# A change to a kernel

A Trainium2 kernel in raw Bass. Each change is traced through the code before it is run; then its result is given, and at the end why.

## The inputs

From the reference program:

~~~python
D_MODEL = 1024
BATCH = 1
SEQ = 512
DEPTH = 1
DEC_BATCH = 8
DEC_SEQ = 8
PAST_LEN = 2048
PAGE_SIZE = 128
M_HEADS = 4
M_HEAD_DIM = 128
M_WIDTH = M_HEADS * M_HEAD_DIM
M_CHUNK = 64
CONV_WIDTH = 4
QK_WIDTH = 2 * M_WIDTH
A_HEADS = 4
A_HEAD_DIM = 128
A_GROUP_WIDTH = A_HEADS * A_HEAD_DIM
WINDOWS = (128, 512, 2048)
DILATIONS = (1, 4, 16)
N_GROUPS = 3
A_OUT_WIDTH = A_GROUP_WIDTH
IN_SPLITS = (QK_WIDTH, M_WIDTH, M_WIDTH, M_HEADS, M_HEADS) + (A_GROUP_WIDTH,) * (3 * N_GROUPS) + (D_MODEL, D_MODEL)
D_IN = sum(IN_SPLITS)
P_HEADS = 8
P_QDIM = 256
P_HALF = P_QDIM // 2
P_NKEYS = 128
P_EXPERTS = P_NKEYS * P_NKEYS
P_TOPK = 16
P_TOKEN_BLOCK = 256
RMS_EPS = 1e-6
kernel_name = 'hybrid_mlstm_dilated_attn_peer_step'
~~~

The reference program's inputs, by name, type and shape:

~~~text
x_prompt: float32 [1, 512, 1024]
x_sample: float32 [8, 8, 1024]
cache_win0_kv: float32 [1, 8, 128, 2, 4, 128]
cache_win1_kv: float32 [1, 8, 512, 2, 4, 128]
cache_win2_kv: float32 [1, 8, 2048, 2, 4, 128]
state_mlstm_C: float32 [1, 8, 4, 128, 128]
state_mlstm_n: float32 [1, 8, 4, 128]
state_mlstm_m: float32 [1, 8, 4]
state_conv: float32 [1, 8, 3, 1024]
c_prompt: float32 [1, 1024]
c_sample: float32 [8, 1024]
w_ada: float32 [1, 1024, 6144]
b_ada: float32 [1, 6144]
g_pre1: float32 [1, 1024]
g_post1: float32 [1, 1024]
g_pre2: float32 [1, 1024]
g_post2: float32 [1, 1024]
w_in: float32 [1, 1024, 8712]
conv_w: float32 [1, 4, 1024]
conv_b: float32 [1, 1024]
b_igate: float32 [1, 4]
b_fgate: float32 [1, 4]
mh_norm_g: float32 [1, 512]
w_a: float32 [1, 512, 1024]
w_b: float32 [1, 512, 1024]
w_out: float32 [1, 1024, 1024]
peer_wq: float32 [1, 1024, 2048]
peer_k1: float32 [1, 128, 128]
peer_k2: float32 [1, 128, 128]
peer_u: float32 [1, 16384, 1024]
peer_v: float32 [1, 16384, 1024]
~~~

## The kernel

This version passes the check below. Parts that the changes do not touch are left out, as marked.

~~~python
from contextlib import ExitStack
import numpy as np
import concourse.bass as bass
from concourse import mybir
F32 = mybir.dt.float32
U32 = mybir.dt.uint32
ALU = mybir.AluOpType
ACT = mybir.ActivationFunctionType
AX = mybir.AxisListType.X
P = 128
D = 1024
KD = D // P
SEQ = 512
PT = SEQ // P
NS, LS = 8, 8
TS = NS * LS
T = SEQ + TS
TH = T // 2
H = 4
G = 3
WINDOWS = (128, 512, 2048)
DILATIONS = (1, 4, 16)
RES = (1, 4, 8)
CW = 4
PH = 8
TOPK = 16
NKEYS = 128
SLOTS = PH * TOPK
EPS = 1e-6
SCALE = float(P) ** -0.5
# ... lines 31 to 36 stand in the diff
    return P if i < PT else TS
def heads_of(i):
    return PH if i < PT else PH // 2
def tile_cols(i):
    return slice(i * P, i * P + tile_rows(i))
# ... lines 42 to 46 left out
def constants():
# ... lines 48 to 55 left out
    for q in range(2):
        own = q * 4 + (row // LS) % 4
        at = row % LS
# ... lines 59 to 86 left out
def broadcast_mid(ap, n, at):
    dims = [list(x) for x in ap.ap]
    return bass.AP(ap.tensor, ap.offset, dims[:at] + [[0, n]] + dims[at:])
# ... lines 90 to 95 left out
def roll_pieces(d):
    out = []
    for g in range(G):
        w, n = WINDOWS[g], max(1, WINDOWS[g] // 256)
        size = (w - LS) * D // n
        for s in range(NS):
            for c in range(n):
                at = c * size
# ... lines 104 to 106 left out
class Chain:
    def __init__(self, eng, sem):
        self.eng, self.sem, self.n = eng, sem, 0
    def step(self, ins):
        self.n += 1
        ins.then_inc(self.sem, 1)
        self.eng.wait_ge(self.sem, self.n)
def modulated_input(nc, k, d, n, held):
# ... lines 115 to 117 left out
    with ExitStack() as ctx:
        sb = lambda n, s, dt=F32: ctx.enter_context(nc.sbuf_tensor(n, s, dt))
# ... lines 120 to 126 left out
        ms = sb("ada_ms", [P, NCH])
        rt = sb("ada_rt", [P, NCH])
        ready = [k.sem(f"ada_w_ready{r}") for r in range(len(ORDER))]
        s_c, s_pad, s_silu, s_mm, s_part, s_fold, s_mod, s_chain, s_ident, s_const, s_x, s_sq, s_ms, s_rt, s_xn, s_tr, s_ev, s_in, s_shift = (
            k.sem("ada_" + name) for name in ("c", "pad", "silu", "mm", "part", "fold", "mod", "chain", "ident", "const", "x",
                                              "sq", "ms", "rt", "xn", "turned", "taken", "input", "shift"))
        ps = k.ps
# ... lines 134 to 262 left out
class LateModulation:
    CHUNKS = 4 * D // CHUNK
    FIRST = 2 * D // CHUNK
    SLOTS = 1
    BANK = 7
    def __init__(self, nc, k, d, ctx):
        sb = lambda n, s: ctx.enter_context(nc.sbuf_tensor(n, s, F32, side="right"))
# ... lines 270 to 272 left out
        self.rows = sb("late_rows", [P, D])
        self.ready = [k.sem(f"late_w_ready{r}") for r in range(self.SLOTS)]
        self.s_mm, self.s_in, self.s_taken, self.s_rows, self.s_out = (
            k.sem("late_" + n) for n in ("mm", "in", "taken", "rows", "out"))
# ... lines 277 to 296 left out
        rows, gain = self.rows, self.gain
# ... lines 298 to 308 left out
    def store(self, sp):
        sp.wait_ge(self.s_rows, 3)
        for j in range(4):
            dst = self.d["rows"].rearrange("n a (w j x) -> n (a w) j x", w=2, j=4)[:, :, j, :]
            sp.dma_start(dst, self.rows[32 * j:32 * j + NC, :].rearrange("n (w x) -> n w x", x=P)).then_inc(self.s_out, 16)
        sp.wait_ge(self.s_out, 64)
def weight_ring(nc, k, name, ctx, slots, side=None):
    ring = Shared()
    ring.w = ctx.enter_context(nc.sbuf_tensor(name + "_ring", [P, slots, KD, CHUNK], F32, side=side))
# ... lines 318 to 320 left out
def project(nc, k, name, rhsT, jobs, early=None, late=None, masks=None, samples=None):
    units = []
    for n, (kind, _, _) in enumerate(jobs):
# ... lines 324 to 327 left out
    with ExitStack() as ctx:
        held = early or weight_ring(nc, k, name, ctx, NR)
        wring, ready, slots = held.w, held.ready, held.slots
        s_mm, s_ev, s_half, s_whole = (k.sem(f"{name}_{n}") for n in ("mm", "taken", "half", "whole"))
        folded = [u for u, (n, j) in enumerate(units) if jobs[n][0] == "token" and j == PT]
        ps = k.ps
        with nc.Block() as block:
            @block.gpsimd
            def _(pool):
                for u in range(len(units)):
                    if k.rolls:
                        pool.wait_ge(s_mm, u + 1)
                        dst, src = k.rolls.pop()
# ... lines 341 to 358 left out
            def _(pe):
                for u, (n, j) in enumerate(units):
# ... lines 361 to 373 left out
                    for c in range(KD):
                        on = dict(start=c == 0, stop=c == KD - 1)
# ... lines 376 to 420 left out
        def take(act, j, r, res, g=g):
# ... lines 422 to 424 left out
class Masks:
    def __init__(self, nc, k, d, ctx):
        self.d = d
        self.tile = ctx.enter_context(nc.sbuf_tensor("pa_masks", [P, G, SEQ], F32))
        self.loaded = k.sem("pa_masks")
# ... lines 430 to 433 left out
class MlstmProjections:
    SLOTS = 2
    BANK = 6
    WIDE = CHUNK // 2
    def __init__(self, nc, k, d, m, ctx):
        self.k, self.m = k, m
        self.ring = ctx.enter_context(nc.sbuf_tensor("mp_ring", [P, self.SLOTS, KD, self.WIDE], F32))
        self.ready = [k.sem(f"mp_w_ready{r}") for r in range(self.SLOTS)]
        self.s_mm, self.s_taken = k.sem("mp_mm"), k.sem("mp_taken")
        self.weights = d["w_mlstm"]
        self.loads = 6
        self.pieces, self.last = [], []
# ... lines 446 to 449 left out
    def load(self, sp, loads):
        for n in loads:
            if n >= self.SLOTS:
                sp.wait_ge(self.s_mm, self.last[n - self.SLOTS])
            sp.dma_start(self.ring[:, n % self.SLOTS], self.weights[n]).then_inc(self.ready[n % self.SLOTS], 16)
    def product(self, pe, count):
        for u in range(self.done_pe, self.done_pe + count):
# ... lines 457 to 461 left out
            w, hT, bank = self.ring[:, n % self.SLOTS], self.k.hT, self.BANK + u % 2
            for c in range(KD):
                on = dict(start=c == 0, stop=c == KD - 1)
# ... lines 465 to 471 left out
    def take(self, act, count):
        m = self.m
        for u in range(self.done_act, self.done_act + count):
            n, j = self.pieces[u]
            res = self.k.ps[:, self.BANK + u % 2, :]
            act.wait_ge(self.s_mm, u + 1)
            if n < 4:
                b = 2 * n + j // 2
                if j % 2 == 0:
                    ins = act.activation(m.raw[:, b, CW - 1:CW - 1 + TH], res[:, 0:TH], ACT.Copy)
                else:
                    act.activation(m.raw[:, b, CW - 1 + TH:CW - 1 + SEQ], res[:, 0:SEQ - TH], ACT.Copy)
# ... lines 484 to 491 stand in the diff
    steps = [(i, h) for i in range(PT) for h in range(H)]
    N = len(steps)
    with ExitStack() as ctx:
        sb = lambda n, s, dt=F32: ctx.enter_context(nc.sbuf_tensor(n, s, dt))
# ... lines 496 to 499 left out
        den = sb("pa_den", [P, N])
        rden = sb("pa_rden", [P, N])
        s_s, s_max, s_exp, s_norm, s_t, s_te, s_pv, s_o, s_chain, s_kv = (
            k.sem("pa_" + n) for n in ("scores", "max", "exp", "norm", "turned", "turned_taken", "pv",
                                       "out", "chain", "kv"))
        ps = k.ps
# ... lines 506 to 509 left out
        with nc.Block() as block:
            @block.sync
            def _(sp):
                mp.load(sp, range(mp.SLOTS))
                for g in range(G):
                    mp.load(sp, range(mp.SLOTS + g, mp.SLOTS + g + 1))
                    sp.dma_start(d["kT_p"][g], a.qk[:, (2 * g + 1) * H:(2 * g + 2) * H, :]).then_inc(s_kv, 16)
# ... lines 517 to 520 left out
            def _(pool):
                for s in range(N):
                    pool.wait_ge(s_t, s + 1)
                    for _ in range(min(3 if s else 4, len(k.rolls))):
                        dst, src = k.rolls.pop()
                        pool.dma_start(dst, src).then_inc(k.s_roll, 16)
# ... lines 527 to 601 left out
class SampleAttention:
# ... lines 603 to 607 left out
    SR = 3
    QUADS = 2
    AQ = NS // QUADS
    QT = AQ * LS
    OLD, NEW = G * P, G * TS
# ... lines 613 to 616 left out
        sb = lambda n, s: ctx.enter_context(nc.sbuf_tensor(n, s, F32))
# ... lines 618 to 625 left out
        self.mx, self.nb, self.den, self.rden = (sb("sa_" + n, [P, self.QUADS]) for n in ("mx", "nb", "den", "rden"))
# ... lines 627 to 633 left out
    def load(self, sp, jobs):
        d, ring = self.d, self.ring
        for n in jobs:
# ... lines 637 to 643 left out
            else:
                for g in sorted({g for g, _ in units}):
                    mine = [(u, r) for u, (g_, r) in enumerate(units) if g_ == g]
                    at, first, many = mine[0][0], mine[0][1], len(mine)
                    dst = ring[:, n % self.SR, at * H * P:(at + many) * H * P].rearrange("p (r n) -> p r n", r=many)
# ... lines 649 to 653 left out
    def places(self, n, g):
        QT = self.QT
        o = [u[0] for u in self.ALL].index(g) * H * QT + QT - LS
        step = H * QT + 1
# ... lines 658 to 680 left out
    def zeros(self, pe, bank, first, n):
        for h in range(H):
            pe.matmul(self.k.ps[h * self.QT:(h + 1) * self.QT, bank, first:first + n], self.spread[:, 0, self.NW * self.QT:],
                      self.k.hT[:, 0, 0:n], start=True, stop=False, skip_group_check=True)
# ... lines 685 to 697 left out
    def product(self, pe, n):
        ps, QT = self.k.ps, self.QT
# ... lines 700 to 703 left out
        for part, units in enumerate(self.UNITS):
# ... lines 705 to 707 left out
            for u, (g, r) in enumerate(units):
                last = s % self.AQ == self.AQ - 1 and r == RES[g] - 1 and (v == 0 or g == G - 1)
                for h in range(H):
                    rows = slice(h * QT, (h + 1) * QT)
                    o = ps[rows, self.OUT, q * P:(q + 1) * P] if v else ps[rows, self.SCORES + q, g * P:(g + 1) * P]
                    at = (w + 1) * QT - (s % self.AQ + 1) * LS
# ... lines 714 to 719 left out
        smask, ps, sc, OLD, NEW = self.smask, self.k.ps, self.sc, self.OLD, self.NEW
# ... lines 721 to 740 left out
    def turn(self, pe):
        OLD, sc, ident = self.OLD, self.sc, self.k.ident
# ... lines 743 to 748 left out
    def take_new(self, act):
        ps, pN = self.k.ps, self.pN
# ... lines 751 to 753 left out
        act.activation(self.pT[:].rearrange("p a n -> p (a n)"),
                       ps[:, self.TURNED:self.TURNED + 2, :].rearrange("p b n -> p (b n)")[:, 0:self.QUADS * G * P],
                       ACT.Copy).then_inc(self.s_taken, 1)
# ... lines 757 to 766 left out
    def take_sums(self, act):
        act.wait_ge(self.s_used, 2 * NS * self.PARTS)
        act.activation(self.sc[:, 0, 0:self.QUADS * P], self.k.ps[:, self.OUT, 0:self.QUADS * P],
                       ACT.Copy).then_inc(self.s_taken, 1)
# ... lines 771 to 783 left out
    def store_new(self, sp):
        k, d = self.k, self.d
        for g in range(G):
            sp.dma_start(d["kT_s"][g], k.qkS[:, (2 * g + 1) * H:(2 * g + 2) * H, :]).then_inc(self.s_out, 16)
        sp.dma_start(d["v_s"], k.vS[0:TS]).then_inc(self.s_out, 16)
    def stored(self, sp):
        sp.wait_ge(self.s_out, 16 * (G + 1))
A_, W_, E_, X_ = range(4)
GATES = ((1, 0), (1, 1), (0, 0), (0, 1))
CG_LOADS = NS * SampleAttention.PARTS
def conv_and_gates(nc, k, d, m, sa):
    RAWS = NS * (CW - 1 + LS)
    with ExitStack() as ctx:
        sb = lambda n, s, dt=F32: ctx.enter_context(nc.sbuf_tensor(n, s, dt))
# ... lines 798 to 804 left out
        carry = sb("cg_carry", [H, T])
        restart = sb("cg_restart", [H, T])
        ig, fg, lf, e, bb = (placed(nc, "cg_" + n, [H, T], k.keep + 4 * T * j)
                             for j, n in enumerate(("ig", "fg", "lf", "e", "b")))
        mt = carry
        WIDE = CHUNK // 2
        ow = placed(nc, "cg_ow", [P, KD, WIDE], k.keep + 4 * T * 5)
        s_wg, ow_ready, s_om, s_ot = k.sem("cg_wg_ready"), k.sem("cg_ow_ready"), k.sem("cg_o_mm"), k.sem("cg_o_taken")
        mprev = sb("cg_mprev", [H, PT + NS])
        mlast = sb("cg_mlast", [H, PT + NS])
# ... lines 815 to 822 stand in the diff
            @block.sync
            def _(sp):
                sp.dma_start(wg[:], d["w_gates"]).then_inc(s_wg, 16)
                for dst, src in ((state[:], "stateT"), (cw[:], "conv_w"), (gb[:], "b_gates")):
                    sp.dma_start(dst, d[src]).then_inc(s_in, 16)
                sp.dma_start(ow[:], d["w_mlstm"][6]).then_inc(ow_ready, 16)
                for dst, src in ((m0[:], "m0"), (carry[:], "c_carry"), (restart[:], "c_restart")):
                    sp.dma_start(dst, d[src]).then_inc(s_in, 16)
                sa.load(sp, range(sa.SR))
                for dst, src in ((m.tri[:], "c_tri"), (m.stri[:], "c_stri"), (m.mhg[:], "mh_norm_g")):
                    sp.dma_start(dst, d[src]).then_inc(m.s_const, 16)
# ... lines 834 to 838 left out
                sp.dma_start(d["conv_p"], newp[:]).then_inc(s_out, 16)
                sp.dma_start(d["conv_s"], news[:]).then_inc(s_out, 16)
                sa.load(sp, range(4 * sa.PARTS, 6 * sa.PARTS))
                sp.wait_ge(s_mn, 2)
                sp.dma_start(d["m_new"], m.new[:]).then_inc(m.s_new, 16)
                sa.load(sp, range(6 * sa.PARTS, CG_LOADS))
                sp.wait_ge(s_out, 32)
# ... lines 846 to 852 stand in the diff
                ins.then_inc(s_sc, 1)
                pool.wait_ge(s_sc, 1)
            @block.tensor
            def _(pe):
# ... lines 857 to 875 left out
                for n in range(4):
                    sa.product(pe, n)
# ... lines 878 to 889 stand in the diff
                mm.then_inc(s_tr, 1)
                for n in range(5, NS - 1):
# ... lines 892 to 896 left out
            def _(act):
                chain = Chain(act, s_one)
                act.wait_ge(s_gm, 1)
                act.wait_ge(s_in, 6 * 16)
# ... lines 901 to 906 left out
                def output_gates(us):
                    for u in us:
# ... lines 909 to 911 left out
                        act.activation(m.o[0:r, j, o:o + WIDE], ps[0:r, 1 + u % 3, 0:WIDE], ACT.Copy).then_inc(s_ot, 1)
# ... lines 913 to 916 left out
                gate_rows(0, ig).then_inc(s_f, 1)
                def silu(b):
                    act.wait_ge(s_cv, b + 1)
                    act.activation(m.qk[:, b, :], m.qk[:, b, :], ACT.Silu).then_inc(s_silu, 1)
# ... lines 921 to 925 left out
                silu(2)
                silu(3)
# ... lines 928 to 934 stand in the diff
                output_gates(range(6, 7))
                silu(5)
# ... lines 937 to 941 left out
            def _(dve):
# ... lines 943 to 945 left out
                dve.wait_ge(s_in, 6 * 16)
# ... lines 947 to 969 left out
                def gate_rows():
# ... lines 971 to 975 left out
                    first = lambda t: t[:, SEQ:T].rearrange("h (s l) -> h s l", s=NS)[:, :, 0]
                    dve.tensor_copy(e[:], ig[:])
                    chain.step(dve.tensor_tensor(mprev[:, PT:], first(lf), m0[:], ALU.add))
                    chain.step(dve.tensor_tensor(first(e), first(e), mprev[:, PT:], ALU.max))
                    chain.step(dve.tensor_tensor(fg[:], lf[:], restart[:], ALU.add))
                    chain.step(dve.tensor_tensor_scan(mt[:], fg[:], e[:], 0.0, ALU.add, ALU.max))
                    mtp, mts = rows(mt)
                    bp, bs = rows(bb)
# ... lines 984 to 987 left out
                    chain.step(dve.tensor_tensor(m.M[:], mt[:], bb[:], ALU.subtract))
# ... lines 989 to 1003 stand in the diff
                convolution(0)
# ... lines 1005 to 1023 left out
class Merge:
# ... lines 1025 to 1028 left out
    def __init__(self, nc, k, d, o, ctx):
        self.k, self.d, self.o = k, d, o
        self.sig = ctx.enter_context(nc.sbuf_tensor("mg_sig", [P, 2, GROUPED], F32))
        self.s_gate, self.s_branch, self.s_sig, self.s_taken, self.s_add = (
            k.sem("mg_" + n) for n in ("gate", "branch", "sigmoid", "taken", "add"))
# ... lines 1034 to 1061 left out
    def take(self, dve, t):
# ... lines 1063 to 1065 left out
        dst = merged[:, b, :] if t < KD else sig
        dve.tensor_tensor(dst, self.k.ps[:, self.BRANCH, self.COLS], sig, ALU.mult).then_inc(self.s_taken, 1)
# ... lines 1068 to 1070 left out
def mlstm_and_merge(nc, k, d, m, sa, o):
    LAST = NCH - 1
    before_sums = lambda c: 2 * c - 1
    after_sums = lambda c: 2 * c
# ... lines 1075 to 1090 stand in the diff
        ms = sb("ml_ms", [P, H])
        rt = sb("ml_rt", [P, H])
        qm = placed(nc, "ml_qm", [P, H, NS * (TS + LS)], m.at_rows)
        vm = placed(nc, "ml_vm", [TS, H, NS, P], m.at_qk)
        mg = Merge(nc, k, d, o, ctx)
        s_in, s_pre, s_e, s_w, s_s, s_mid, s_iw, s_h1, s_ms, s_rt, s_hn, s_tr, s_tt, s_c, s_vm, s_su, s_sc, s_dec, s_z, s_qm, s_out, s_chain = (
            k.sem("ml_" + n) for n in ("in", "pre", "expo", "w", "s", "mid", "inter", "sum", "ms", "root", "h", "turned",
                                       "turned_taken", "state", "vmask", "seq_update", "seq_state", "decayed", "zero",
                                       "qmask", "out", "chain"))
# ... lines 1100 to 1110 stand in the diff
                mg.load(sp, 1)
                cache(NS)
# ... lines 1113 to 1121 left out
                sp.wait_ge(sa.s_used, 2 * NS * sa.PARTS)
                for n in range(2):
# ... lines 1124 to 1147 stand in the diff
                ins.then_inc(s_qm, 1)
# ... lines 1149 to 1162 stand in the diff
                    r, cols = tile_rows(c), tile_cols(c)
                    if c >= 1:
                        pe.wait_ge(s_c, c)
                        pe.wait_ge(s_iw, c)
                        pe.wait_ge(s_h1, c)
                    for h in range(H):
                        o = h * P
                        pe.transpose(ps[0:r, 0, o:o + P], m.qk[:, H + h, cols], k.ident[:])
                        pe.matmul(ps[0:r, 1, o:o + r], k.sel[:, o:o + r], m.M[:, cols], start=True, stop=True)
                        mm = pe.matmul(ps[0:r, 2, o:o + r], m.qk[:, H + h, cols], m.qk[:, h, cols],
                                       start=True, stop=True)
                    mm.then_inc(s_pre, 1)
                def sums(c):
# ... lines 1176 to 1206 stand in the diff
                    pe.wait_ge(s_hn, c + 1)
# ... lines 1208 to 1214 stand in the diff
                        pe.wait_ge(s_sc, h)
                    vh = vm[:, h].rearrange("p s n -> p (s n)")
                    for half in range(2):
                        mm = pe.matmul(ps[:, UPDATE[h][half], :], kw[0:TS, h, :], vh[:, half * CHUNK:(half + 1) * CHUNK],
# ... lines 1219 to 1240 left out
                pe.wait_ge(s_h1, NCH)
# ... lines 1242 to 1255 left out
            def _(act):
# ... lines 1257 to 1259 left out
                for c in range(NCH):
                    r, cols = tile_rows(c), tile_cols(c)
                    act.wait_ge(s_e, c + 1)
                    for h in range(H):
                        ins = act.activation(w[0:r, h, 0:r], w[0:r, h, 0:r], ACT.Exp, bias=m.cols[0:r, c, A_, h:h + 1])
# ... lines 1265 to 1268 left out
                        mg.sigmoid(act, before_sums(c))
                    if c == LAST:
# ... lines 1271 to 1277 stand in the diff
                    if c == LAST:
                        sa.take_out(act)
                        mg.sigmoid(act, TAIL)
                    act.wait_ge(s_ms, c + 1)
                    act.activation(rt[0:r], ms[0:r], ACT.Sqrt).then_inc(s_rt, 1)
                    act.wait_ge(s_tr, c + 1)
                    act.wait_ge(m.s_const, 48)
                    for h in range(H):
                        ins = act.activation(k.hmT[:, h, cols], ps[:, 4, h * P:h * P + r], ACT.Copy,
# ... lines 1287 to 1291 left out
            def _(dve):
# ... lines 1293 to 1296 left out
                for c in range(NCH):
# ... lines 1298 to 1300 left out
                    dve.tensor_tensor(w[0:r, :, 0:r], broadcast_mid(mask, H, 1), by_head(1, r)[:, :, 0:r],
                                      ALU.subtract).then_inc(s_e, 1)
                    for h in range(H):
                        dve.tensor_scalar(kw[0:r, h, :], by_head(0, r)[:, h, :], m.cols[0:r, c, X_, h:h + 1], None,
                                          ALU.mult)
                    dve.wait_ge(s_w, c + 1)
                    dve.tensor_tensor(sT[0:r, :, 0:r], w[0:r, :, 0:r], by_head(2, r)[:, :, 0:r],
# ... lines 1308 to 1311 left out
                    elif c < LAST:
                        sa.lay(dve, NS + 2 * c)
# ... lines 1314 to 1344 stand in the diff
                    mg.take(dve, after_sums(c))
                    if c == LAST:
# ... lines 1347 to 1364 stand in the diff
                    mg.take(dve, TAIL + 1 + h)
                for t in range(TAIL + 1 + H, mg.UNITS):
                    mg.take(dve, t)
GROUP = 2
GROUPED = GROUP * P
REST = T - GROUPED
# ... lines 1371 to 1374 left out
QUERY_BANK, SCORE_BANK, SUM_BANK, SIDE_BANK = 0, 1, 2, 6
# ... lines 1376 to 1393 left out
    u, step = divmod(g - SIDE_FIRST, 3)
    return (u + SIDE_EARLY, step) if 0 <= u < 2 * KD - SIDE_EARLY and step < 2 else None
def side_product(g):
    b, step = divmod(g - SIDE_FIRST - 3 * (2 * KD - SIDE_EARLY), 2)
    return b if 0 <= b < KD and step == 0 else None
def side_tile(g):
    i, step = divmod(g - SIDE_FIRST - 3 * (2 * KD - SIDE_EARLY) - 2 * KD, 14)
    return (i + GROUP, step) if 0 <= i < NCH - GROUP else None
RING = 10
BATCH = 2
# ... lines 1404 to 1407 left out
WIDE = RING + 2
# ... lines 1409 to 1415 left out
def output_and_experts(nc, k, d, e, front):
    with ExitStack() as ctx:
        sb = lambda n, s, dt=F32: ctx.enter_context(nc.sbuf_tensor(n, s, dt))
        ring, gate2, fy = e.ring, e.gf[:, 0:2], e.gf[:, 2]
        ss = sb("op_ss", [P, 2, NCH, 2])
        ms = sb("op_ms", [P, 2, NCH])
        rt = sb("op_rt", [P, 2, NCH])
        rs = sb("op_rs", [P, 2, NCH])
        s_mm, s_sq, s_ms, s_rt, s_y1, s_x1, s_h2, s_tr, s_tt = (
            k.sem("op_" + n) for n in ("mm", "square", "ms", "root", "taken", "x1", "h2", "turned", "turned_taken"))
# ... lines 1426 to 1453 left out
        arrived = [k.sem(f"pr_row{r}") for r in range(WIDE)]
        s_keys, s_in, s_q, s_qt, s_sc, s_sct, s_nt, s_ex, s_idx, s_dot, s_gel, s_dg, s_v, s_cf, s_fsq, s_fms, s_frt, s_ft, s_y, s_out, s_chain, s_act = (
            k.sem("pr_" + n) for n in ("keys", "in", "query", "query_taken", "scores", "scores_taken", "top", "exp",
# ... lines 1457 to 1461 left out
        ps = k.ps
# ... lines 1463 to 1470 left out
        with nc.Block() as block:
# ... lines 1472 to 1547 left out
            def _(pe):
                def query(r, piece):
                    cols = query_span(r, piece)
# ... lines 1551 to 1808 left out
            def _(dve):
# ... lines 1810 to 1860 left out
                def finish(i):
                    r, kind, bank = tile_rows(i), int(i == PT), SUM_BANK + 2 * (i % GROUP)
# ... lines 1863 to 1879 left out
                def trunk_of(i):
                    r, rows, bank = tile_rows(i), front.rows_s if i == PT else front.rows_p, 2 * i if i < GROUP else SIDE_BANK
# ... lines 1882 to 1884 left out
                    for n in range(2):
                        cols = slice(n * CHUNK, (n + 1) * CHUNK)
# ... lines 1887 to 1896 left out
                def input_of(i):
                    r, rows = tile_rows(i), front.rows_s if i == PT else front.rows_p
# ... lines 1899 to 1904 left out
                def rest_merged(u):
                    dst = side_sig[1] if u % 2 else front.rest[:, u // 2, :]
                    dve.wait_ge(s_sig, u + 1)
                    dve.wait_ge(s_branch, u + 1)
                    dve.tensor_tensor(dst, ps[:, SIDE_BANK + 1, 0:REST], side_sig[u % 2], ALU.mult).then_inc(s_taken, 1)
# ... lines 1910 to 1956 left out
def build(nc, d):
    with ExitStack() as ctx:
        sb = lambda n, s, dt=F32, c=ctx: c.enter_context(nc.sbuf_tensor(n, s, dt))
# ... lines 1960 to 1965 left out
        k.sem = early_sem
        k.ps = ctx.enter_context(nc.psum_tensor("ps", [P, 8, 512], F32))
        k.ident = sb("ident", [P, P])
# ... lines 1969 to 1979 left out
        with ExitStack() as att, ExitStack() as beside:
# ... lines 1981 to 1988 left out
            with ExitStack() as pa:
                a = Shared()
                a.qk = sb("a_qk", [P, 2 * G * H, SEQ], F32, pa)
# ... lines 1992 to 1997 left out
                o.unit = ctx.enter_context(nc.sbuf_tensor("side_unit", [P, 2, KD + H, P], F32, side="right"))
                o.merged = ctx.enter_context(nc.sbuf_tensor("merged", [P, KD, GROUPED], F32, side="right"))
# ... lines 2000 to 2006 stand in the diff
            nc.clear_and_free_semaphores(k.early)
            nc.all_engine_barrier()
            k.sem = lambda n: ctx.enter_context(nc.semaphore(n))
# ... lines 2010 to 2012 left out
            o.s_w = [k.sem(f"op_w{n}") for n in range(2)]
            o.unit_ready = [k.sem(f"side_unit_ready{u}") for u in range(2)]
            ls = lambda n, s: att.enter_context(nc.sbuf_tensor(n, s, F32))
# ... lines 2016 to 2023 stand in the diff
            conv_and_gates(nc, k, d, m, sa)
            raws.close()
# ... lines 2026 to 2031 left out
        e.wq_ready = k.sem("pr_wq_ready")
        e.first = trunk[:, 0:4, 0:GROUPED]
# ... lines 2034 to 2041 left out
        o.s_xr = [k.sem(f"op_x{i}") for i in range(GROUP, NCH)]
        o.s_r, o.s_x, o.s_rs = k.sem("op_rows"), k.sem("op_x"), k.sem("op_sample_rows")
        output_and_experts(nc, k, d, e, o)
def kernel(**inputs):
# ... lines 2046 to 2048 left out
    W = H * P
    w_in = a["w_in"][0]
    at = np.cumsum([0, 2 * W, W, W, H, H] + [W] * (3 * G) + [D, D]).tolist()
# ... lines 2052 to 2060 left out
    ins = {
# ... lines 2062 to 2070 left out
        "b_gates": np.tile(np.concatenate([np.stack([a["b_igate"][0], a["b_fgate"][0]], 1),
                                           np.zeros((32 - H, 2), np.float32)]), (4, 1)),
        "w_merge": np.stack([np.concatenate([by_row(part(14 + br)[:, o:o + P]), by_row(a[name][0][:, o:o + P])], 1)
                             for o in range(0, D, P) for br, name in enumerate(("w_a", "w_b"))]),
# ... lines 2075 to 2081 stand in the diff
        "peer_wq": chunks(a["peer_wq"][0], 2 * P),
        "keysT": np.stack([a["peer_k1"][0].T, a["peer_k2"][0].T], 1),
        "uv": np.concatenate([a["peer_u"][0], a["peer_v"][0]], 1),
# ... lines 2085 to 2091 left out
    ins["kcacheA"] = np.concatenate(kc[:2], 2)
    ins["kcacheB"] = kc[2]
    ins.update(constants())
# ... lines 2095 to 2101 stand in the diff
    nc = bacc.Bacc("TRN2", target_bir_lowering=False, num_devices=1)
    d = {n: nc.dram_tensor("in_" + n, x.shape, mybir.dt.from_np(x.dtype), kind="ExternalInput").ap()
         for n, x in ins.items()}
    d.update({n: nc.dram_tensor("out_" + n, s, F32, kind="ExternalOutput").ap() for n, s in outs.items()})
    d["rows"] = nc.dram_tensor("rows", (NC, 4, D), F32, kind="Internal").ap()
    build(nc, d)
    res = run_bass_kernel_spmd(nc, [{"in_" + n: x for n, x in ins.items()}], core_ids=[0]).results[0]
    r = {n: np.asarray(res["out_" + n]).reshape(s) for n, s in outs.items()}
    win_p, win_s = [], []
    for g in range(G):
# ... lines 2112 to 2114 left out
        win_p.append(np.stack([keys, vals], 1)[SEQ - keep:][None, None])
        nk = r["kT_s"][g].transpose(2, 1, 0).reshape(NS, LS, H, P)
# ... lines 2117 to 2125 stand in the diff
~~~

## The check

Each version is built for the chip and then run in the instruction-level simulator with its race detector on. The run must end, and the outputs must be finite and agree with the reference within bounds. A version can fail by a data race, a semaphore race, a deadlock, NaN or inf, wrong values, a read of memory that it has not written, or a refusal by the build. The simulator fills memory that was never written with NaN and refuses most reads of bytes that still belong to an earlier tile.

## Change 1, to the kernel above

~~~diff
--- before.py
+++ after.py
@@ -31,6 +31,8 @@
 NEG = -1e30
 NC = NS + 1
 CHUNK = 512
+WITH = P + 1
+STEP = P + 2
 NR = 3
 NCH = PT + 1
 def tile_rows(i):
@@ -484,8 +486,9 @@
                     out = m.rawS[:, b].rearrange("p (s l) -> p s l", s=NS)[:, :, CW - 1:CW - 1 + LS]
                     ins = act.activation(out, res[:, SEQ - TH:TH].rearrange("p (s l) -> p s l", s=NS), ACT.Copy)
             else:
-                r, o = tile_rows(j), n % 2 * self.WIDE
-                ins = act.activation(m.v[0:r, j, o:o + self.WIDE], res[0:r, 0:self.WIDE], ACT.Copy)
+                r, first = tile_rows(j), n % 2 * H // 2
+                ins = act.activation(m.v[0:r, j, first:first + H // 2, 0:P],
+                                     res[0:r, 0:self.WIDE].rearrange("p (h n) -> p h n", n=P), ACT.Copy)
             ins.then_inc(self.s_taken, 1)
         self.done_act += count
 def prompt_attention(nc, k, d, a, m):
@@ -815,8 +818,10 @@
         s_in, s_st, s_gm, s_gt, s_lf, s_f, s_cv, s_silu, s_rows, s_exp, s_tr, s_chain, s_out, s_new, s_mn, s_sc = (
             k.sem("cg_" + n) for n in ("in", "state", "gate_mm", "gate_taken", "logf", "f_abs", "conv", "silu", "rows",
                                        "exp", "turned", "chain", "out", "new", "mnew", "kscale"))
-        s_one = k.sem("cg_act")
+        s_one, s_zero = k.sem("cg_act"), k.sem("cg_rows_zero")
         ps = k.ps
+        def row_of(kind):
+            return m.rows[32 * kind:32 * kind + H]
         def rows(t):
             return t[:, 0:SEQ].rearrange("h (c t) -> h c t", c=PT), t[:, SEQ:T].rearrange("h (s l) -> h s l", s=NS)
         with nc.Block() as block:
@@ -846,7 +851,8 @@
             @block.gpsimd
             def _(pool):
                 sa.zero(pool)
-                pool.memset(m.ones[:], 1.0)
+                pool.memset(m.rows, 0.0).then_inc(s_zero, 1)
+                pool.memset(m.v[:, :, :, P:WITH], 1.0)
                 pool.wait_ge(s_silu, 2 * H)
                 for b in range(H, 2 * H):
                     ins = pool.tensor_scalar(m.qk[:, b, :], m.qk[:, b, :], SCALE, None, ALU.mult)
@@ -878,12 +884,10 @@
                     output_gate(n + 2)
                 sa.product(pe, 4)
                 pe.wait_ge(s_exp, 1)
+                kinds = k.ident[:].rearrange("p (a x) -> p a x", x=32)[:, :, 0:H]
                 for c in range(NCH):
                     r = tile_rows(c)
-                    for kind in range(4):
-                        o = (c * 4 + kind) * H
-                        mm = pe.matmul(ps[0:r, 4, o:o + H], m.rows[:, kind, tile_cols(c)], k.ident[0:H, 0:H],
-                                       start=True, stop=True)
+                    pe.matmul(ps[0:r, 4, c * 4 * H:(c + 1) * 4 * H], m.rows[:, tile_cols(c)], kinds, start=True, stop=True)
                 for h in range(H):
                     mm = pe.matmul(ps[:, 0, h * (PT + NS):(h + 1) * (PT + NS)], k.sel[:, h * P:(h + 1) * P],
                                    m.decay[:], start=True, stop=True)
@@ -928,7 +932,7 @@
                 output_gates(range(4, 5))
                 act.wait_ge(s_rows, 1)
                 for kind in (W_, E_, X_):
-                    act.activation(m.rows[:, kind, :], m.rows[:, kind, :], ACT.Exp)
+                    act.activation(row_of(kind), row_of(kind), ACT.Exp)
                 act.activation(m.decay[:], m.decay[:], ACT.Exp).then_inc(s_exp, 1)
                 output_gates(range(5, 6))
                 silu(4)
@@ -989,15 +993,16 @@
                     Mp, Ms = rows(m.M)
                     dve.tensor_copy(mlast[:, 0:PT], Mp[:, :, P - 1])
                     dve.tensor_copy(mlast[:, PT:], Ms[:, :, LS - 1])
-                    chain.step(dve.tensor_tensor(m.rows[:, A_, :], ig[:], bb[:], ALU.subtract))
-                    chain.step(dve.tensor_scalar(m.rows[:, E_, :], mt[:], -1.0, None, ALU.mult))
+                    dve.wait_ge(s_zero, 1)
+                    chain.step(dve.tensor_tensor(row_of(A_), ig[:], bb[:], ALU.subtract))
+                    chain.step(dve.tensor_scalar(row_of(E_), mt[:], -1.0, None, ALU.mult))
                     for kind, sign in ((W_, 0), (X_, 1)):
-                        outp, outs = rows(m.rows[:, kind, :])
+                        outp, outs = rows(row_of(kind))
                         if kind == W_:
                             dve.tensor_tensor(outp, broadcast_mid(mprev[:, 0:PT], P, 2), Mp, ALU.subtract)
                             dve.tensor_tensor(outs, broadcast_mid(mprev[:, PT:], LS, 2), Ms, ALU.subtract)
                         else:
-                            ap_, as_ = rows(m.rows[:, A_, :])
+                            ap_, as_ = rows(row_of(A_))
                             dve.tensor_tensor(outp, ap_, broadcast_mid(mlast[:, 0:PT], P, 2), ALU.subtract)
                             dve.tensor_tensor(outs, as_, broadcast_mid(mlast[:, PT:], LS, 2), ALU.subtract)
                     dve.tensor_tensor(m.decay[:], mprev[:], mlast[:], ALU.subtract).then_inc(s_rows, 1)
@@ -1075,16 +1080,14 @@
     TAIL = 2 * LAST + 1
     with ExitStack() as ctx:
         sb = lambda n, s, dt=F32: ctx.enter_context(nc.sbuf_tensor(n, s, dt))
-        C = sb("ml_C", [P, H, P])
-        n_ = sb("ml_n", [P, H])
-        C0 = sb("ml_C0", [P, NS, H, P])
-        n0 = sb("ml_n0", [P, NS, H])
+        C = sb("ml_C", [P, H, STEP])
+        C0 = sb("ml_C0", [P, NS, H, STEP])
         tri, stri, mhg = m.tri, m.stri, m.mhg
         w = sb("ml_w", [P, H, P])
         sT = sb("ml_sT", [P, H, P])
         kw = sb("ml_kw", [P, H, P])
-        iw = sb("ml_iw", [P, H, P])
-        hn = sb("ml_hn", [P, H, P])
+        iw = sb("ml_iw", [P, H, STEP])
+        hn = sb("ml_hn", [P, H, STEP])
         dn = sb("ml_dn", [P, H])
         rd = sb("ml_rd", [P, H])
         ss = sb("ml_ss", [P, H])
@@ -1100,11 +1103,17 @@
         ps = k.ps
         UPDATE = ((1, 2), (3, 7), (1, 2), (3, 7))
         by_head = lambda bank, r: ps[0:r, bank, :].rearrange("p (h t) -> p h t", h=H)
+        INTRA, INTER, NEXT = 1, 2, 3
+        LAST_HEAD = {INTRA: (0, 0), INTER: (4, 0), NEXT: (0, STEP)}
+        def summed(bank, h, r):
+            bank, o = (bank, h * STEP) if h < H - 1 else LAST_HEAD[bank]
+            return ps[0:r, bank, o:o + WITH]
+        def early_heads(bank, r):
+            return ps[0:r, bank, 0:(H - 1) * STEP].rearrange("p (h n) -> p h n", n=STEP)
         with nc.Block() as block:
             @block.sync
             def _(sp):
                 sp.dma_start(C0[:], d["C0"]).then_inc(s_in, 16)
-                sp.dma_start(n0[:], d["n0"]).then_inc(s_in, 16)
                 def cache(n):
                     sa.load(sp, range(n * sa.PARTS, (n + 1) * sa.PARTS))
                 mg.load(sp, 0)
@@ -1124,24 +1133,21 @@
                     sp.dma_start(o.w[:, n], d["w_out"][n]).then_inc(o.s_w[n], 16)
                 sp.wait_ge(s_c, PT)
                 sp.dma_start(d["C_p"], C[:]).then_inc(s_out, 16)
-                sp.dma_start(d["n_p"], n_[:]).then_inc(s_out, 16)
                 sa.store_new(sp)
                 for t in range(TAIL, mg.UNITS - 2):
                     mg.load(sp, t + 2)
                 sp.wait_ge(s_sc, 1 + H)
                 sp.dma_start(d["C_s"], C0[:]).then_inc(s_out, 16)
-                sp.dma_start(d["n_s"], n0[:]).then_inc(s_out, 16)
                 for t in range(mg.UNITS, mg.UNITS + 2):
                     mg.load(sp, t)
-                sp.wait_ge(s_out, 64)
+                sp.wait_ge(s_out, 32)
                 sp.wait_ge(m.s_new, 16)
                 sa.stored(sp)
             @block.gpsimd
             def _(pool):
                 pool.memset(C[:], 0.0).then_inc(s_z, 1)
-                pool.memset(n_[:], 0.0).then_inc(s_z, 1)
                 pool.memset(qm[:], 0.0).then_inc(s_z, 1)
-                pool.wait_ge(s_z, 3)
+                pool.wait_ge(s_z, 2)
                 for h in range(H):
                     out = qm[:, h, :].rearrange("p (s r) -> p s r", r=TS + LS)[:, :, 0:LS]
                     ins = pool.tensor_copy(out, m.qk[:, h, SEQ:T].rearrange("p (s l) -> p s l", s=NS))
@@ -1149,14 +1155,15 @@
                 pool.wait_ge(s_qm, 1)
                 pool.wait_ge(s_pre, NCH)
                 for h in range(H):
-                    pool.tensor_tensor(vm[:, h], broadcast_mid(m.v[0:TS, LAST, h * P:(h + 1) * P], NS, 1),
+                    pool.tensor_tensor(vm[:, h], broadcast_mid(m.v[0:TS, LAST, h, 0:P], NS, 1),
                                        broadcast_mid(k.block[:], P, 2), ALU.mult).then_inc(s_vm, 1)
-                pool.wait_ge(s_in, 32)
+                pool.wait_ge(s_in, 16)
                 pool.wait_ge(s_mid, NCH)
                 dec = m.dcols[:, :, PT:].rearrange("p h s -> p s h")
                 for s in range(NS):
-                    pool.tensor_tensor(C0[:, s], C0[:, s], broadcast_mid(dec[:, s], P, 2), ALU.mult)
-                pool.tensor_tensor(n0[:], n0[:], dec, ALU.mult).then_inc(s_dec, 1)
+                    both = C0[:, s, :, 0:WITH]
+                    ins = pool.tensor_tensor(both, both, broadcast_mid(dec[:, s], WITH, 2), ALU.mult)
+                ins.then_inc(s_dec, 1)
             @block.tensor
             def _(pe):
                 def scores(c):
@@ -1176,31 +1183,20 @@
                     r, cols = tile_rows(c), tile_cols(c)
                     pe.wait_ge(s_s, c + 1)
                     if c == 0:
-                        pe.wait_ge(s_z, 3)
+                        pe.wait_ge(s_z, 2)
                     if c == LAST:
                         pe.wait_ge(s_qm, 1)
-                        pe.wait_ge(s_in, 32)
+                        pe.wait_ge(s_in, 16)
                     for h in range(H):
-                        o = h * P
-                        vh = m.v[0:r, c, o:o + P]
-                        pe.matmul(ps[0:r, 1, o:o + P], sT[0:r, h, 0:r], vh, start=True, stop=True)
-                        pe.matmul(ps[0:r, 0, h:h + 1], sT[0:r, h, 0:r], m.ones[0:r, 0:1], start=True, stop=True)
+                        vh = m.v[0:r, c, h, 0:WITH]
+                        pe.matmul(summed(INTRA, h, r), sT[0:r, h, 0:r], vh, start=True, stop=True)
                         if c < LAST:
-                            pe.matmul(ps[0:r, 2, o:o + P], m.qk[:, h, cols], C[:, h, :], start=True, stop=True)
-                            pe.matmul(ps[0:r, 0, H + h:H + h + 1], m.qk[:, h, cols], n_[:, h:h + 1],
-                                      start=True, stop=True)
-                            pe.matmul(ps[:, 3, o:o + P], kw[0:r, h, :], vh, start=True, stop=True)
-                            mm = pe.matmul(ps[:, 0, 2 * H + h:2 * H + h + 1], kw[0:r, h, :], m.ones[0:r, 0:1],
-                                           start=True, stop=True)
+                            pe.matmul(summed(INTER, h, r), m.qk[:, h, cols], C[:, h, 0:WITH], start=True, stop=True)
+                            mm = pe.matmul(summed(NEXT, h, P), kw[0:r, h, :], vh, start=True, stop=True)
                         else:
                             for s in range(NS):
-                                on = dict(start=s == 0, stop=s == NS - 1)
-                                q = qm[:, h, s * TS:(s + 1) * TS]
-                                pe.matmul(ps[0:r, 2, o:o + P], q, C0[:, s, h, :], **on)
-                            for s in range(NS):
-                                on = dict(start=s == 0, stop=s == NS - 1)
-                                q = qm[:, h, s * TS:(s + 1) * TS]
-                                mm = pe.matmul(ps[0:r, 0, H + h:H + h + 1], q, n0[:, s, h:h + 1], **on)
+                                mm = pe.matmul(summed(INTER, h, r), qm[:, h, s * TS:(s + 1) * TS], C0[:, s, h, 0:WITH],
+                                               start=s == 0, stop=s == NS - 1)
                     mm.then_inc(s_mid, 1)
                 def turn(c):
                     r = tile_rows(c)
@@ -1208,7 +1204,7 @@
                     if c >= 1:
                         pe.wait_ge(s_tt, c)
                     for h in range(H):
-                        mm = pe.transpose(ps[:, 4, h * P:h * P + r], hn[0:r, h, :], k.ident[0:r, 0:r])
+                        mm = pe.transpose(ps[:, 4, h * P:h * P + r], hn[0:r, h, 0:P], k.ident[0:r, 0:r])
                     mm.then_inc(s_tr, 1)
                 def update(h):
                     if h >= 2:
@@ -1271,7 +1267,7 @@
                         sa.take_sums(act)
                     act.wait_ge(s_mid, c + 1)
                     for h in range(H):
-                        ins = act.activation(iw[0:r, h, :], by_head(2, r)[:, h, :], ACT.Copy,
+                        ins = act.activation(iw[0:r, h, 0:WITH], summed(INTER, h, r), ACT.Copy,
                                              scale=m.cols[0:r, c, W_, h:h + 1])
                     ins.then_inc(s_iw, 1)
                     mg.sigmoid(act, after_sums(c))
@@ -1314,31 +1310,31 @@
                     if c >= 1:
                         mg.take(dve, before_sums(c))
                     dve.wait_ge(s_mid, c + 1)
-                    chain.step(dve.tensor_tensor(dn[0:r], ps[0:r, 0, H:2 * H], m.cols[0:r, c, W_, :], ALU.mult))
-                    chain.step(dve.tensor_tensor(dn[0:r], ps[0:r, 0, 0:H], dn[0:r], ALU.add))
-                    chain.step(dve.scalar_tensor_tensor(dn[0:r], dn[0:r], -1.0, dn[0:r], ALU.mult, ALU.max))
-                    chain.step(dve.tensor_tensor(dn[0:r], dn[0:r], m.cols[0:r, c, E_, :], ALU.max))
-                    chain.step(dve.reciprocal(rd[0:r], dn[0:r]))
                     if c < LAST:
                         for h in range(H):
-                            dc = m.dcols[:, h, c:c + 1]
-                            dve.scalar_tensor_tensor(C[:, h, :], C[:, h, :], dc, ps[:, 3, h * P:(h + 1) * P],
-                                                     ALU.mult, ALU.add)
-                        chain.step(dve.tensor_tensor(n_[:], n_[:], m.dcols[:, :, c], ALU.mult))
-                        dve.tensor_tensor(n_[:], n_[:], ps[:, 0, 2 * H:3 * H], ALU.add).then_inc(s_c, 1)
+                            ins = dve.scalar_tensor_tensor(C[:, h, 0:WITH], C[:, h, 0:WITH], m.dcols[:, h, c:c + 1],
+                                                           summed(NEXT, h, P), ALU.mult, ALU.add)
+                        ins.then_inc(s_c, 1)
                     dve.wait_ge(s_iw, c + 1)
                     if c >= 1:
                         dve.wait_ge(s_tr, c)
-                    dve.tensor_tensor(hn[0:r], iw[0:r], by_head(1, r), ALU.add).then_inc(s_h1, 1)
+                    dve.tensor_tensor(hn[0:r, 0:H - 1, 0:WITH], iw[0:r, 0:H - 1, 0:WITH], early_heads(INTRA, r)[:, :, 0:WITH],
+                                      ALU.add)
+                    dve.tensor_tensor(hn[0:r, H - 1, 0:WITH], iw[0:r, H - 1, 0:WITH], summed(INTRA, H - 1, r),
+                                      ALU.add).then_inc(s_h1, 1)
                     dve.wait_ge(s_h1, c + 1)
+                    den = hn[0:r, :, P]
+                    chain.step(dve.scalar_tensor_tensor(dn[0:r], den, -1.0, den, ALU.mult, ALU.max))
+                    chain.step(dve.tensor_tensor(dn[0:r], dn[0:r], m.cols[0:r, c, E_, :], ALU.max))
+                    chain.step(dve.reciprocal(rd[0:r], dn[0:r]))
                     if c == 0:
                         dve.wait_ge(m.s_o, 1)
                     for h in range(H):
-                        ins = dve.scalar_tensor_tensor(hn[0:r, h, :], hn[0:r, h, :], rd[0:r, h:h + 1],
+                        ins = dve.scalar_tensor_tensor(hn[0:r, h, 0:P], hn[0:r, h, 0:P], rd[0:r, h:h + 1],
                                                        m.o[0:r, c, h * P:(h + 1) * P], ALU.mult, ALU.mult)
                     chain.step(ins)
                     for h in range(H):
-                        ins = dve.tensor_tensor_reduce(iw[0:r, h, :], hn[0:r, h, :], hn[0:r, h, :], 1.0, 0.0, ALU.mult,
+                        ins = dve.tensor_tensor_reduce(iw[0:r, h, 0:P], hn[0:r, h, 0:P], hn[0:r, h, 0:P], 1.0, 0.0, ALU.mult,
                                                        ALU.add, ss[0:r, h:h + 1])
                     chain.step(ins)
                     dve.tensor_scalar(ms[0:r], ss[0:r], 1.0 / P, EPS, ALU.mult, ALU.add).then_inc(s_ms, 1)
@@ -1347,18 +1343,19 @@
                         mg.take(dve, TAIL)
                     dve.wait_ge(s_rt, c + 1)
                     chain.step(dve.reciprocal(rd[0:r], rt[0:r]))
-                    dve.tensor_tensor(hn[0:r], hn[0:r], broadcast_mid(rd[0:r], P, 2), ALU.mult).then_inc(s_hn, 1)
+                    dve.tensor_tensor(hn[0:r, :, 0:P], hn[0:r, :, 0:P], broadcast_mid(rd[0:r], P, 2),
+                                      ALU.mult).then_inc(s_hn, 1)
                     if 1 <= c < LAST:
                         sa.lay(dve, NS + 2 * c + 1)
-                dve.wait_ge(s_in, 32)
+                dve.wait_ge(s_in, 16)
                 dve.wait_ge(s_dec, 1)
                 dve.wait_ge(s_su, 1)
-                dve.tensor_tensor(n0[:].rearrange("p s h -> p h s"), n0[:].rearrange("p s h -> p h s"),
-                                  ps[:, 0, 0:H * NS].rearrange("p (h s) -> p h s", h=H), ALU.add).then_inc(s_sc, 1)
+                n0 = C0[:, :, :, P].rearrange("p s h -> p h s")
+                dve.tensor_tensor(n0, n0, ps[:, 0, 0:H * NS].rearrange("p (h s) -> p h s", h=H), ALU.add).then_inc(s_sc, 1)
                 for h in range(H):
                     dve.wait_ge(s_su, h + 2)
                     for half in range(2):
-                        dst = C0[:, 4 * half:4 * half + 4, h, :]
+                        dst = C0[:, 4 * half:4 * half + 4, h, 0:P]
                         ins = dve.tensor_tensor(dst, dst, ps[:, UPDATE[h][half], :].rearrange("p (s n) -> p s n", n=P),
                                                 ALU.add)
                     ins.then_inc(s_sc, 1)
@@ -2000,7 +1997,7 @@
                 k.keep = nc.sbuf_top
                 ms = lambda n, s: ml.enter_context(nc.sbuf_tensor(n, s, F32, side="right"))
                 m = Shared()
-                m.v, m.o = ms("m_v", [P, NCH, H * P]), ms("m_o", [P, NCH, H * P])
+                m.v, m.o = ms("m_v", [P, NCH, H, STEP]), ms("m_o", [P, NCH, H * P])
                 rs = lambda n, s: raws.enter_context(nc.sbuf_tensor(n, s, F32, side="right"))
                 m.raw, m.rawS = rs("m_raw", [P, 2 * H, CW - 1 + SEQ]), rs("m_rawS", [P, 2 * H, NS * (CW - 1 + LS)])
                 prompt_attention(nc, k, d, a, m)
@@ -2016,8 +2013,9 @@
             m.at_qk = aligned(nc.sbuf_base)
             m.qk = ls("m_qk", [P, 2 * H, T])
             m.at_rows = aligned(nc.sbuf_base)
-            m.rows, m.M, m.decay = ls("m_rows", [H, 4, T]), ls("m_M", [H, T]), ls("m_decay", [H, PT + NS])
-            m.cols, m.dcols, m.ones = ls("m_cols", [P, NCH, 4, H]), ls("m_dcols", [P, H, PT + NS]), ls("m_ones", [P, 1])
+            m.rows = ls("m_rows", [P, 4, T])[:, 0, :]
+            m.M, m.decay = ls("m_M", [H, T]), ls("m_decay", [H, PT + NS])
+            m.cols, m.dcols = ls("m_cols", [P, NCH, 4, H]), ls("m_dcols", [P, H, PT + NS])
             m.tri, m.stri, m.mhg = ls("m_tri", [P, P]), ls("m_stri", [P, TS]), ls("m_mhg", [P, H])
             m.new = ls("m_new", [H, 1 + NS])
             m.s_const, m.s_new, m.s_o = k.sem("m_const"), k.sem("m_new_out"), k.sem("m_output_gate")
@@ -2075,7 +2073,9 @@
         "conv_w": np.concatenate([a["conv_w"][0], a["conv_b"]]).reshape(CW + 1, 2 * H, P).transpose(2, 1, 0),
         "stateT": a["state_conv"][0].reshape(NS, CW - 1, 2 * H, P).transpose(3, 2, 0, 1),
         "m0": a["state_mlstm_m"][0].T,
-        "C0": a["state_mlstm_C"][0].transpose(2, 0, 1, 3), "n0": a["state_mlstm_n"][0].transpose(2, 0, 1),
+        "C0": np.concatenate([a["state_mlstm_C"][0].transpose(2, 0, 1, 3),
+                              a["state_mlstm_n"][0].transpose(2, 0, 1)[..., None],
+                              np.zeros((P, NS, H, STEP - WITH), np.float32)], 3),
         "mh_norm_g": a["mh_norm_g"][0].reshape(H, P).T,
         "w_out": chunks(a["w_out"][0]),
         "w_out_b": np.stack([by_row(a["w_out"][0][:, o:o + P]) for o in range(0, D, P)]),
@@ -2095,7 +2095,7 @@
     ins = {n: np.ascontiguousarray(x) for n, x in ins.items()}
     outs = {
         "y_p": (SEQ, D), "y_s": (TS, D), "kT_p": (G, P, H, SEQ), "v_p": (G, P, PT, W), "kT_s": (G, P, H, TS),
-        "v_s": (TS, G, W), "C_p": (P, H, P), "n_p": (P, H), "C_s": (P, NS, H, P), "n_s": (P, NS, H),
+        "v_s": (TS, G, W), "C_p": (P, H, STEP), "C_s": (P, NS, H, STEP),
         "m_new": (H, 1 + NS), "conv_p": (P, 2 * H, CW - 1), "conv_s": (P, 2 * H, NS, CW - 1),
         **{f"win{g}_s": (NS, (WINDOWS[g] - LS) * D) for g in range(G)},
     }
@@ -2117,9 +2117,9 @@
         nv = r["v_s"][:, g].reshape(NS, LS, H, P)
         old = r[f"win{g}_s"].reshape(NS, WINDOWS[g] - LS, 2, H, P)
         win_s.append(np.concatenate([old, np.stack([nk, nv], 2)], 1)[None])
-    C_s = r["C_s"].transpose(1, 2, 0, 3)[None]
+    C_s, n_s = r["C_s"][..., 0:P].transpose(1, 2, 0, 3)[None], r["C_s"][..., P].transpose(1, 2, 0)[None]
     return (r["y_p"][None], r["y_s"].reshape(NS, LS, D), *win_p,
-            r["C_p"].transpose(1, 0, 2)[None, None], r["n_p"].T[None, None], r["m_new"][:, 0][None, None],
+            r["C_p"][..., 0:P].transpose(1, 0, 2)[None, None], r["C_p"][..., P].T[None, None], r["m_new"][:, 0][None, None],
             r["conv_p"].transpose(2, 1, 0).reshape(1, 1, CW - 1, 2 * W), *win_s,
-            C_s, r["n_s"].transpose(1, 2, 0)[None], r["m_new"][:, 1:].T[None],
+            C_s, n_s, r["m_new"][:, 1:].T[None],
             r["conv_s"].transpose(2, 3, 1, 0).reshape(1, NS, CW - 1, 2 * W))
~~~

### Trace

1. The diff, hunk by hunk.
- Constants: WITH=129, STEP=130.
- `MlstmProjections.take`: the v copy goes to `m.v[0:r, j, first:first+2, 0:P]`.
- conv_and_gates: new `s_zero` and `row_of`. Pool zeroes `m.rows` and sets column P of `m.v` to one. One matmul per chunk replaces four, in bank 4. ACT and DVE address kinds at partitions 32*kind.
- mlstm: n is folded into C and C0 as column 128. `summed` places heads 0-2 in banks 1, 2 and 3, and head 3 in bank 0 offset 0, bank 4 offset 0 and bank 0 offset 130.
- Counts: `s_z` 3 to 2, `s_in` 32 to 16, `s_out` 64 to 32.
- DVE: denominator reads move after `s_h1`.
- build/host: `m.v` shape, `m.rows` as an AP of [P, T], `m.ones` gone, and C0, C_p and C_s widened.

2. Projection copy. `first = n % 2 * H // 2` gives 0 for n=4 and (1*4)//2=2 for n=5. The source `res[0:r, 0:256]` splits as (h n) with n=128, giving [r,2,128]. The destination has the same shape, so both halves cover heads 0-3.

3. Rows layout. `ls("m_rows", [P, 4, T])[:, 0, :]` keeps 4*576*4 = 9216 B per partition. `ml_qm` needs 4*8*72*4 = 9216 B at `m.at_rows`, so it still fits. Kinds A, W, E, X start at partitions 0, 32, 64, 96. Could a DVE op have two SBUF inputs in different quadrants, the hang case the Trainium skill describes under VectorE? A_: `ig`, `bb`, both placed [H,T] at partition 0. W_: `mprev`, `Mp` at 0. X_: `row_of(A_)` is partitions 0-3 and `mlast` is at 0. Only outputs move to 32, 64 and 96, so no such pair exists.

4. Gather matmul. Stationary is `m.rows[:, tile_cols(c)]`, K=128. Moving is `kinds`, [128,4,4], picking ident columns 32a+h. Output column a*4+h receives rows[32a+h], which is the old order (c*4+kind)*H+h; c=4 ends at column 80. The 112 other partitions must be finite: `pool.memset(m.rows, 0.0)` writes all 128 over T columns. Is it before the DVE writes? `dve.wait_ge(s_zero, 1)` precedes `row_of(A_)`. PE follows through `s_rows` then `s_exp`. Output and moving have 16 elements each, r by 16, in one bank.

5. Ones column. `pool.memset(m.v[:, :, :, P:WITH], 1.0)` covers all chunks and heads. ACT wrote 0:P in the attention block, so the bytes are disjoint. PE first reads `m.v[0:r, c, h, 0:WITH]` in the mlstm block. Column 129 is never read. The memset belongs to an earlier block, before mlstm's semaphores.

6. PSUM ranges. Heads 0-2 end at 260+129=389. Bank 0 holds INTRA at 0:129 and NEXT at 130:259; bank 4 holds INTER at 0:129. All are within 512 words, without overlap.

7. Bank 0 reuse. For chunk c, `scores` transposes fill bank 0, and DVE reads them into `kw` before producing `sT`. `sums` starts with `pe.wait_ge(s_s, c + 1)`, so reads precede writes. `scores(1)` overwrites bank 0 after `s_c`, `s_iw`, `s_h1` reach 1. `s_c` is on the last NEXT read and `s_h1` on the last INTRA read. The tail update follows `pe.wait_ge(s_h1, NCH)`.

8. Bank 4 reuse is the new hazard: does sums(c+1) write it while ACT still copies turn(c)? sums has no wait on `s_tt`. Take sums(1): it needs `s_s`=2, whose DVE instruction follows `dve.wait_ge(s_w, 2)`. ACT's exp for chunk 1 sits after the chunk 0 loop, whose end waits `s_tr`=1 and copies bank 4. The Trainium skill calls ScalarE a strict FIFO queue, and the later exp's increment follows those copies. So turn(0) and its copies precede sums(1), and likewise for c=3 to 4. In the other direction, turn(c) waits `s_hn`=c+1, which follows `s_iw`=c+1, the bank 4 read.

9. Bank collisions after `s_mid`: DVE reads NEXT in 3 and 0 while ACT reads INTER in 2 and 4. DVE touches INTRA (1, 0) later. No bank is shared. PE work in between comes from merge and sample products whose bank numbers are left out; bank 4 was already this stage's through `turn`.

10. Accumulation. At c=4, for each h, eight matmuls run with `start=s == 0` into bank 2, or bank 4 for h=3. The only matmul issued around each group is INTRA in bank 1 or 0. No foreign start clears a group's bits in the middle. For h=3, c<4, NEXT's start clears bank 0 bits, but INTRA there is already complete and the data stays.

11. Semaphores. `s_z` has two increments (C, qm); pool and PE wait 2. `s_in` has one DMA of 16, so the three printed waits at 16 are the full count. `s_out` has C_p and C_s, 32. `s_sc` is one plus H=5, and `C_s` waits 5. `s_dec` is on the last of eight pool multiplies.

12. Arithmetic. iw column 128 is W*(q·n); hn column 128 adds the intra sum. Then max(-den, den), max with E and the reciprocal match the removed chain. `dve.wait_ge(s_h1, c + 1)` precedes the read, and each dependent op is a chain step. C column 128 becomes n*dc plus kw summed over ones, as before. DVE writes C only after `s_mid`; the next read is behind `s_c`.

13. Uninitialised bytes. C is memset over all 130 columns; C0 arrives with a zero pad. C_p and C_s store both. Pads of hn and iw are not touched: turn uses `hn[0:r, h, 0:P]`, the reduce uses 0:P, the final scale 0:P.

14. Tail. `both` is [P,4,129] and the broadcast of dec[:, s] at axis 2 matches. `n0 = C0[:, :, :, P]` viewed p h s is [P,4,8], as is bank 0's 32 words. Host: `[..., P]` of [P,H,STEP] transposed is [H,P]; C_s gives [NS,H,P]. Both match.

15. Space. C +16, C0 +128, iw and hn +32 each, `m.v` +160 B. The total cannot be formed from printed lines, and growth is under 400 B. Whether left-out lines still name `m.ones` cannot be seen.

16. No fault follows from the printed lines. The riskiest access is head 3's INTER sum in bank 4, closed by `pe.wait_ge(s_s, c + 1)` through `s_w` and ACT's order. Remaining risk is in unprinted bank users and allocation. The forecast is a pass.

Verdict before the run: it passes the check (chance of passing: 83 in 100).

### Result

The version passed the check. It also gave the right result on a Trainium2 chip.

## Why change 1 passed

A near version failed with a data race:

~~~text
PsumBankConflict: PSUM bank conflict (core 0): Activation READ(ps) and the earlier DVE READ(ps) both use PSUM bank 2, partitions 0-31, and nothing orders them: the earlier instruction is DVE instruction #356 and engine Activation is only synchronized with DVE instructions through #349.
Prior Instruction I-4707 : DVE TensorTensor wait:S[ml_mid]>=1 out=[dt.float32@ml_dn_set:[[4, 128], [1, 3]]] in=[dt.float32@ps_set+1152:[[4096, 128], [130, 3]], dt.float32@m_cols_set+4:[[80, 128], [1, 3]]] op=AluOpType.mult 
[cut]
~~~

From that version to this one (the hunks that bear on the fault; 2 others are left out):

~~~diff
--- before.py
+++ after.py
@@ -1087,6 +1087,6 @@
         sT = sb("ml_sT", [P, H, P])
         kw = sb("ml_kw", [P, H, P])
-        iw = sb("ml_iw", [P, H, P])
-        hn = sb("ml_hn", [P, H, P])
+        iw = sb("ml_iw", [P, H, STEP])
+        hn = sb("ml_hn", [P, H, STEP])
         dn = sb("ml_dn", [P, H])
         rd = sb("ml_rd", [P, H])
@@ -1105,7 +1105,8 @@
         by_head = lambda bank, r: ps[0:r, bank, :].rearrange("p (h t) -> p h t", h=H)
         INTRA, INTER, NEXT = 1, 2, 3
+        LAST_HEAD = {INTRA: (0, 0), INTER: (4, 0), NEXT: (0, STEP)}
         def summed(bank, h, r):
-            at = (bank, h * STEP) if h < H - 1 else (0, (bank - INTRA) * STEP)
-            return ps[0:r, at[0], at[1]:at[1] + WITH]
+            bank, o = (bank, h * STEP) if h < H - 1 else LAST_HEAD[bank]
+            return ps[0:r, bank, o:o + WITH]
         def early_heads(bank, r):
             return ps[0:r, bank, 0:(H - 1) * STEP].rearrange("p (h n) -> p h n", n=STEP)
@@ -1267,5 +1268,5 @@
                     act.wait_ge(s_mid, c + 1)
                     for h in range(H):
-                        ins = act.activation(iw[0:r, h, :], summed(INTER, h, r)[:, 0:P], ACT.Copy,
+                        ins = act.activation(iw[0:r, h, 0:WITH], summed(INTER, h, r), ACT.Copy,
                                              scale=m.cols[0:r, c, W_, h:h + 1])
                     ins.then_inc(s_iw, 1)
@@ -1310,34 +1311,29 @@
                         mg.take(dve, before_sums(c))
                     dve.wait_ge(s_mid, c + 1)
-                    some, last = slice(0, H - 1), slice(H - 1, H)
-                    dve.tensor_tensor(dn[0:r, some], early_heads(INTER, r)[:, :, P], m.cols[0:r, c, W_, some], ALU.mult)
-                    chain.step(dve.tensor_tensor(dn[0:r, last], summed(INTER, H - 1, r)[:, P:WITH], m.cols[0:r, c, W_, last],
-                                                 ALU.mult))
-                    dve.tensor_tensor(dn[0:r, some], early_heads(INTRA, r)[:, :, P], dn[0:r, some], ALU.add)
-                    chain.step(dve.tensor_tensor(dn[0:r, last], summed(INTRA, H - 1, r)[:, P:WITH], dn[0:r, last], ALU.add))
-                    chain.step(dve.scalar_tensor_tensor(dn[0:r], dn[0:r], -1.0, dn[0:r], ALU.mult, ALU.max))
-                    chain.step(dve.tensor_tensor(dn[0:r], dn[0:r], m.cols[0:r, c, E_, :], ALU.max))
-                    chain.step(dve.reciprocal(rd[0:r], dn[0:r]))
                     if c < LAST:
                         for h in range(H):
-                            dc = m.dcols[:, h, c:c + 1]
-                            ins = dve.scalar_tensor_tensor(C[:, h, 0:WITH], C[:, h, 0:WITH], dc, summed(NEXT, h, P),
-                                                           ALU.mult, ALU.add)
+                            ins = dve.scalar_tensor_tensor(C[:, h, 0:WITH], C[:, h, 0:WITH], m.dcols[:, h, c:c + 1],
+                                                           summed(NEXT, h, P), ALU.mult, ALU.add)
                         ins.then_inc(s_c, 1)
                     dve.wait_ge(s_iw, c + 1)
                     if c >= 1:
                         dve.wait_ge(s_tr, c)
-                    dve.tensor_tensor(hn[0:r, some], iw[0:r, some], early_heads(INTRA, r)[:, :, 0:P], ALU.add)
-                    dve.tensor_tensor(hn[0:r, H - 1], iw[0:r, H - 1], summed(INTRA, H - 1, r)[:, 0:P],
+                    dve.tensor_tensor(hn[0:r, 0:H - 1, 0:WITH], iw[0:r, 0:H - 1, 0:WITH], early_heads(INTRA, r)[:, :, 0:WITH],
+                                      ALU.add)
+                    dve.tensor_tensor(hn[0:r, H - 1, 0:WITH], iw[0:r, H - 1, 0:WITH], summed(INTRA, H - 1, r),
                                       ALU.add).then_inc(s_h1, 1)
                     dve.wait_ge(s_h1, c + 1)
+                    den = hn[0:r, :, P]
+                    chain.step(dve.scalar_tensor_tensor(dn[0:r], den, -1.0, den, ALU.mult, ALU.max))
+                    chain.step(dve.tensor_tensor(dn[0:r], dn[0:r], m.cols[0:r, c, E_, :], ALU.max))
+                    chain.step(dve.reciprocal(rd[0:r], dn[0:r]))
                     if c == 0:
                         dve.wait_ge(m.s_o, 1)
                     for h in range(H):
-                        ins = dve.scalar_tensor_tensor(hn[0:r, h, :], hn[0:r, h, :], rd[0:r, h:h + 1],
+                        ins = dve.scalar_tensor_tensor(hn[0:r, h, 0:P], hn[0:r, h, 0:P], rd[0:r, h:h + 1],
                                                        m.o[0:r, c, h * P:(h + 1) * P], ALU.mult, ALU.mult)
                     chain.step(ins)
                     for h in range(H):
-                        ins = dve.tensor_tensor_reduce(iw[0:r, h, :], hn[0:r, h, :], hn[0:r, h, :], 1.0, 0.0, ALU.mult,
+                        ins = dve.tensor_tensor_reduce(iw[0:r, h, 0:P], hn[0:r, h, 0:P], hn[0:r, h, 0:P], 1.0, 0.0, ALU.mult,
                                                        ALU.add, ss[0:r, h:h + 1])
                     chain.step(ins)
~~~

The riskiest place is after `s_mid`, which releases ACT and DVE together. ACT copies the INTER sums from PSUM banks 2 and 4, so DVE must stay out of both. It does: before `dve.wait_ge(s_iw, c + 1)` its only reads of these sums are NEXT, in banks 3 and 0, and the inter part of the denominator travels in `iw[0:r, h, 0:WITH]`. DVE takes it from SBUF as `den = hn[0:r, :, P]`.

The near version let DVE read `early_heads(INTER, r)[:, :, P]` straight after `s_mid`. The message's `ps_set+1152` is 2*512+128: bank 2, column 128, step 130, three heads. The Activation partner is likely the copy `summed(INTER, h, r)[:, 0:P]`, with nothing ordering the two reads. The near `summed` also put head 3's INTER and NEXT both in bank 0, at 130 and 260, so ACT and DVE would likely have met there too (not run). `INTER: (4, 0)` separates them.

The rule comes from the message and agrees with the Trainium skill's PSUM page: two engines in one bank and quadrant collide, even for two reads in disjoint columns. The kernel before the change kept the denominators in bank 0, away from ACT's bank 2. The version ran correctly on the chip.

The trace in hindsight. Step 9 decided it: it sets DVE's banks 3 and 0 beside ACT's 2 and 4 and finds none shared. Step 12 adds that the denominator comes from `hn`, though neither step says that reading it from PSUM would have raced. The recounts hold: 9216 B, column 80, 112 partitions, end 389, `s_sc` 5, `s_out` 32, and growth of 16+128+32+32+160 = 368 B.

Step 8 assumed that ACT's exp raises `s_w`, a line left out. Step 9 left the merge and sample banks open, and step 15 left space and `m.ones` open. The result settles that the build accepts the kernel and that the simulator finds no conflict there.

To carry over. When a matmul result gains a column that another engine used to read elsewhere, list which engines read each PSUM bank between the shared semaphore and the next wait. Two unordered reads of one bank and quadrant by ScalarE and VectorE collide even in disjoint columns.
